# A change to a kernel

A Trainium2 kernel in raw Bass. Each change is traced through the code before it is run; then its result is given, and at the end why.

## The inputs

From the reference program:

~~~python
D_MODEL = 1024
BATCH = 1
SEQ = 256
DEPTH = 2
N_EVEN = (DEPTH + 1) // 2
N_ODD = DEPTH // 2
RMS_EPS = 1e-6
A_HEADS = 8
A_KV_HEADS = 2
A_HEAD_DIM = 64
A_WINDOW = 128
B_HEADS = 4
B_KEY_DIM = 64
B_VAL_DIM = 128
B_GATE_RANK = 16
B_GATE_TAU = 16.0
B_CHUNK = 64
C_HEADS = 8
C_HEAD_DIM = 128
C_BLOCK = 256
C_TOPK = 3
C_ROW_BLOCK = 128
REL_BUCKETS = 32
REL_MAX_DIST = 128
REL_HEADS = 8
MOE_GROUPS = 4
MOE_EXPERTS_PER_GROUP = 8
MOE_EXPERTS = MOE_GROUPS * MOE_EXPERTS_PER_GROUP
MOE_TOPK = 2
MOE_HIDDEN = 512
MOE_ROW_BLOCK = 128
EVEN_SPLITS = (A_HEADS * A_HEAD_DIM, A_KV_HEADS * A_HEAD_DIM, A_KV_HEADS * A_HEAD_DIM,
               B_HEADS * B_KEY_DIM, B_HEADS * B_KEY_DIM, B_HEADS * B_VAL_DIM,
               B_HEADS * B_VAL_DIM, B_GATE_RANK)
EVEN_IN = sum(EVEN_SPLITS)
EVEN_MIX = A_HEADS * A_HEAD_DIM + B_HEADS * B_VAL_DIM
ODD_MIX = C_HEADS * C_HEAD_DIM
DEPTH_2 = 1
NSA_HEADS = 8
NSA_KV_GROUPS = 2
NSA_HEAD_DIM = 64
CMP_LEN = 32
CMP_STRIDE = 16
def setup_inputs(seed=0):
    out = dict(first_inputs(seed))
    for name, value in second_inputs(seed + 1).items():
        if name != "x":
            out[name + "_2"] = value
    return out
def setup_inputs(seed=0):
    import zlib
    import numpy as np
    out = dict(_drawn_inputs(seed))
    spreads = {}
    factors = {'a_q_norm': 3.801,
     'a_k_norm': 2.677,
     'a_sinks': 3.364,
     'c_q_norm': 8.0,
     'c_k_norm': 5.949,
     'moe_b_group': 4.232,
     'moe_b_expert': 3.59,
     'attn_norm_2': 5.194,
     'cmp_pos_2': 28.352,
     'hg_norm_2': 32.728,
     'ffn_norm_2': 11.629,
     'b_grp_2': 9.439,
     'b_rtr_2': 35.191,
     'final_norm_2': 26.838}
    for name, (base, spread) in spreads.items():
        noise = np.random.default_rng([zlib.crc32(name.encode()), seed]).standard_normal(out[name].shape)
        drawn = base * np.exp(spread * noise) if base else spread * noise
        out[name] = jnp.asarray(drawn.astype(out[name].dtype))
    for name, factor in factors.items():
        out[name] = (out[name] * factor).astype(out[name].dtype)
    return out
~~~

## The kernel

This version passes the check below. Parts that the changes do not touch are left out, as marked.

~~~python
import math
import concourse.bass as bass
from concourse import mybir
F32 = mybir.dt.float32
I32 = mybir.dt.int32
ALU = mybir.AluOpType
ACT = mybir.ActivationFunctionType
AX = mybir.AxisListType
P = 128
TOK = 256
TILES = TOK // P
D = 1024
DC = D // P
E = 32
FF = 512
GROUPS = 4
PER_GROUP = 8
BLOCK = 64
SEATS = BLOCK // TILES
PICKS = 2 * P
# ... lines 21 to 29 left out
LEVELS = (32, 16, 8, 4, 2, 1)
ROPE_DIM = 16
ROPE_THETA = 500000.0
CMP_LEN, CMP_STRIDE = 32, 16
N_CMP = (TOK - CMP_LEN) // CMP_STRIDE + 1
# ... lines 35 to 38 left out
    def sem(self, name):
        self.sems.append(self.nc.alloc_semaphore(name=f"{self.name}_{name}"))
        return self.sems[-1]
# ... lines 42 to 47 left out
class Chain:
    def __init__(self, eng, sem):
        self.eng, self.sem, self.n = eng, sem, 0
    def __call__(self, ins):
        self.n += 1
        ins.then_inc(self.sem, 1)
        self.eng.wait_ge(self.sem, self.n)
# ... lines 55 to 60 stand in the diff
                       (mem["rt"][:, :, GROUPS:], w_rtr.rearrange("(p c) n -> p c n", p=P)),
                       (mem["rb"][:, 0:GROUPS], b_grp.partition_broadcast(P)),
# ... lines 63 to 82 stand in the diff
    def prefetch(self, sp):
        self.load_router(sp)
        for u in range(2):
            self.load_up(sp, u, u, 0)
            self.load_down(sp, u, u, 0)
def expert_stage(nc, stage, experts, x, h, hT, gate1, scale2, shift2, gate2, norm_w, consts, mem, ps, x_banks, turn_banks, following=None, store=None,
                 opens=False):
    sem = stage.sem
    rt, rb = mem["rt"], mem["rb"]
    ident, tri, ones, iota, order = (consts[k] for k in ("ident", "tri", "ones", "iota", "order"))
    small = mem["small"]
    slots, comb, nsteps, starts = mem["slots"], mem["comb"], mem["nsteps"], mem["starts"]
    selw, sorted_x = mem["selw"], mem["sorted_x"]
# ... lines 96 to 105 stand in the diff
    bank_acc, bank_H, bank_T, bank_G, bank_Y = ps[0:4], ps[4], ps[5], ps[6], ps[7]
    rt_landed, w1_landed, w3_landed, w2_landed = experts.rt_landed, experts.w1_landed, experts.w3_landed, experts.w2_landed
    out_made, x_kept, squared, root_asked, root_done, root_ready, rows_ready = (
        sem(n) for n in ("out_made", "x_kept", "squared", "root_asked", "root_done", "root_ready", "rows_ready"))
    x_turned, xT_act, xT_dve, weights_ready, offset_done = (sem(n) for n in ("x_turned", "xT_act", "xT_dve", "weights_ready", "offset"))
    logits_done, picked, placed, counted, steps_ready = sem("logits"), sem("picked"), sem("placed"), sem("counted"), sem("steps")
    exp_done, exp_asked = sem("exp_done"), sem("exp_asked")
    sel_built, selw_built, gathered, sorted_act, sorted_dve = (sem(n) for n in ("sel_built", "selw_built", "gathered", "sorted_act", "sorted_dve"))
    starts_ready, xw_ready, first_dve = sem("starts"), sem("xw"), sem("first_dve")
    sel_turned, selT_copied = sem("sel_turned"), sem("selT_copied")
    w1_used, up_done, silu_done, hm_ready, turned, hT_copied = (
        sem("w1_used"), sem("up"), sem("silu"), sem("hm"), sem("turned"), sem("hT_copied"))
    down_done, dve_step = sem("down"), sem("dve_step")
    y_copied = [sem("y_act"), sem("y_dve")] if gate2 is None else [sem("y_gated")]
    scattered = [sem(f"scattered{b}") for b in range(4)]
    if store is not None:
        end_ready, stored = sem("end_ready"), sem("stored")
    if store is not None or opens:
# ... lines 124 to 129 left out
    RANK, FIRST, COUNT = (bank_T[:, i * TILES * E:(i + 1) * TILES * E] for i in range(3))
    PLACE, OFFSET = bank_Y[:, 0:TILES * E], bank_T[:, 0:NR]
    HALF = FF // 2
# ... lines 133 to 139 stand in the diff
    PAIRS = E // 2
    def steps(eng):
        return eng.value_load(nsteps[0:1, 0:1], min_val=1, max_val=ROUNDS)
    def wait_sorted(eng, n):
        eng.wait_ge((sorted_act, sorted_dve)[n % 2], n // 2 + 1)
    def sync(sp, loads=None):
        sp.wait_ge(out_made, 4)
# ... lines 147 to 166 stand in the diff
                refill(0, off)
            with sp.Fori(1, E // 6) as k:
                for off in range(6):
                    refill(k, off)
# ... lines 171 to 180 stand in the diff
        if following is not None:
            for n, freed in zip(range(following.AHEAD), (w1_used, up_done, down_done)):
                sp.wait_ge(freed, rounds * E)
                following.load(sp, n)
        if store is not None:
            sp.wait_ge(xw_ready, rounds * E + 1)
            loads(sp)
            for t in range(TILES):
                for c in range(2):
                    cols = slice(c * 512, (c + 1) * 512)
# ... lines 191 to 195 left out
        for half in range(2):
# ... lines 197 to 199 left out
    def tensor(pe):
# ... lines 201 to 211 left out
        for b in range(4):
            nc.tensor.matmul(bank_acc[b][:, :], ident[:, :], x[:, b // 2, (b % 2) * 512:(b % 2) * 512 + 512], start=True, stop=True)
# ... lines 214 to 217 left out
        m.then_inc(placed, 1)
# ... lines 219 to 222 left out
        for n, (t, c) in enumerate(GATHERS):
            if c == 0:
                pe.wait_ge(rows_ready, t + 1)
                pe.wait_ge(sel_built, t + 1)
# ... lines 227 to 247 stand in the diff
                m = nc.tensor.transpose(HT[:, c, :], hm[:, c::2], ident[:, :])
            m.then_inc(turned, 1)
        def down(e, slot, nth, fresh=False):
            pe.wait_ge(hT_copied, e + 1)
            if not fresh:
                for c in y_copied:
                    pe.wait_ge(c, e)
            pe.wait_ge(w2_landed[slot], nth * 16)
            for k in range(4):
                for half in range(2):
                    m = nc.tensor.matmul(bank_Y[64 * half:64 * half + 64, :],
                                         hTs[:, k % 2, (k // 2) * 64:(k // 2) * 64 + 64],
                                         experts.slots[slot][2][:, k, half * 512:half * 512 + 512],
                                         start=(k == 0), stop=(k == 3), skip_group_check=True)
# ... lines 262 to 277 stand in the diff
        rounds = steps(pe)
        with pe.Fori(0, rounds) as r:
# ... lines 280 to 333 stand in the diff
        return place(xw[:, 0, c, t * SEATS:(t + 1) * SEATS], XG[n % len(XG)][:, 0:SEATS], c)
    def all_columns(n, place):
        t, c = GATHERS[n]
        return place(sorted_x[:, c, t, 0:PICKS], XG[n % len(XG)], c)
    def first_window(eng_copy, t, chunks):
        return eng_copy(xw[:, 0, 0:chunks, t * SEATS:(t + 1) * SEATS], sorted_x[:, 0:chunks, t, 0:SEATS])
    def scalar(act):
# ... lines 341 to 344 left out
        def root(t):
            act.wait_ge(root_asked, t + 1)
            nc.scalar.activation(rs[:, t:t + 1], total[:, t:t + 1], ACT.Sqrt, scale=1.0 / D).then_inc(root_done, 1)
# ... lines 348 to 350 left out
        def scale_rows(t):
            act.wait_ge(root_ready, t + 1)
            nc.scalar.activation(h[:, t, :].rearrange("q (c p) -> q c p", c=DC), x[:, t, :].rearrange("q (p c) -> q c p", c=DC), ACT.Copy,
                                 scale=rs[:, t:t + 1]).then_inc(rows_ready, 1)
# ... lines 355 to 372 left out
        for n in range(0, len(GATHERS), 2):
            act.wait_ge(gathered, n + 1)
# ... lines 375 to 381 left out
        act.wait_ge(sorted_act, len(GATHERS) // 2)
        act.wait_ge(sorted_dve, len(GATHERS) // 2)
        act.wait_ge(starts_ready, 1)
        act.wait_ge(steps_ready, 1)
        rounds = steps(act)
# ... lines 387 to 391 left out
        with act.Fori(0, rounds) as r:
            def hidden(e, u, first=False):
                act.wait_ge(up_done, e + 1)
                if not first:
                    act.wait_ge(hm_ready, e)
                nc.scalar.activation(sil, H1[u], ACT.Silu).then_inc(silu_done, 1)
            def result(e, u):
                if gate2 is None:
                    act.wait_ge(down_done, e + 1)
                    copy_y(nc.scalar.copy, u, 0).then_inc(y_copied[0], 1)
# ... lines 402 to 407 left out
            with act.Fori(1, PAIRS - 1) as i:
# ... lines 409 to 415 left out
            hidden(r * E + (E - 1), 1)
            window(0, r * E + E)
# ... lines 418 to 424 stand in the diff
            act.wait_ge(end_asked, t + 1)
            nc.scalar.activation(rs[:, t:t + 1], total[:, t:t + 1], ACT.Sqrt, scale=1.0 / D).then_inc(end_root, 1)
        if opens:
# ... lines 428 to 435 left out
            nc.scalar.activation(h[:, 1, 512:], bank_acc[3], ACT.Copy, scale=rs[:, 1:2])
        elif store is None:
            for b in (1, 3):
                finished(b, rounds, act, nc.scalar.copy)
        else:
# ... lines 441 to 447 stand in the diff
                nc.scalar.activation(rs[:, t:t + 1], total[:, t:t + 1], ACT.Sqrt, scale=1.0 / D).then_inc(end_root, 1)
    def prepare(dve, link):
        dve.wait_ge(norm_w.landed, 16 * norm_w.marked)
        if scale2 is not None:
# ... lines 452 to 454 left out
        nc.vector.memset(floor, D * EPS)
        link(nc.vector.tensor_tensor(turned_rows, turned_rows, eye, ALU.mult))
        link(nc.vector.tensor_reduce(wT, turned_rows, AX.X, ALU.add))
        if shift2 is not None:
# ... lines 459 to 468 left out
    def vector(dve):
        link = Chain(dve, dve_step)
# ... lines 471 to 495 left out
        ask(1)
        keep_turned(1)
# ... lines 498 to 504 stand in the diff
            dve.wait_ge(offset_done, 1)
            link(nc.vector.tensor_tensor(rb, OFFSET, rb, ALU.add))
# ... lines 507 to 527 left out
        orders = order[:, 0:E].unsqueeze(1).to_broadcast([P, TILES, E])
# ... lines 529 to 541 left out
        link(nc.vector.tensor_tensor(oh2, keyed, bc(key2, E), ALU.is_equal))
        dve.sem_inc(picked, 1)
        nc.vector.tensor_tensor(gdiff, gl, bc(gmax, GROUPS), ALU.subtract)
# ... lines 545 to 555 stand in the diff
        seats = small[:, 3:5, :]
        dve.wait_ge(placed, 1)
        link(nc.vector.tensor_tensor(seats, picks, PLACE.unsqueeze(1).to_broadcast([P, 2, TILES * E]), ALU.mult))
        link(nc.vector.tensor_reduce(places, seats.rearrange("p k (t n) -> p (k t) n", t=TILES), AX.X, ALU.add))
        for t in range(TILES):
            link(nc.vector.tensor_scalar(sel[t], iota[:, 0:PICKS], places[:, t:t + 1], None, ALU.is_equal))
            nc.vector.scalar_tensor_tensor(sel[t], iota[:, 0:PICKS], places[:, TILES + t:TILES + t + 1], sel[t],
                                           ALU.is_equal, ALU.add).then_inc(sel_built, 1)
        def normed(out, rows, c):
            if shift2 is None:
                return nc.vector.tensor_scalar(out, rows, wT[:, c:c + 1], None, ALU.mult)
            return nc.vector.tensor_scalar(out, rows, wT[:, c:c + 1], shT[:, c:c + 1], ALU.mult, ALU.add)
        def keep_sorted(n):
            dve.wait_ge(gathered, n + 1)
# ... lines 570 to 592 left out
        base = by_tile(small[:, 3, :])
        link(nc.vector.tensor_tensor(keyed, oh1, oh2, ALU.add))
        link(nc.vector.scalar_tensor_tensor(base, by_tile(RANK), 1000.0, keyed, ALU.add, ALU.mult))
        for k in range(ROUNDS):
            m = nc.vector.tensor_scalar(slots[:, :, k * E:(k + 1) * E], base, 1000.0 + SEATS * k, None, ALU.subtract)
# ... lines 598 to 605 left out
        nc.vector.tensor_tensor(oh1, oh1, bc(w_b, E), ALU.mult)
        link(nc.vector.tensor_tensor(oh2, oh2, bc(w_a, E), ALU.mult))
        for k in range(ROUNDS):
# ... lines 609 to 614 stand in the diff
                q = r * PAIRS + i
                for u in range(2):
                    e = r * E + i * 2 + u
                    dve.wait_ge(silu_done, e + 1)
# ... lines 619 to 625 stand in the diff
                    dve.wait_ge(down_done, e + 1)
# ... lines 627 to 634 stand in the diff
                link(nc.vector.scalar_tensor_tensor(total[:, t:t + 1], halves[:, t, 0:1], halves[:, t, 1:2], floor, ALU.add, ALU.add))
                dve.sem_inc(end_asked, 1)
            def invert_end(t):
# ... lines 638 to 641 left out
            nc.vector.tensor_copy(x[:, 0, 0:512], bank_acc[0])
            ask_end(0)
            link(nc.vector.tensor_copy(x[:, 0, 512:], bank_acc[1]))
# ... lines 645 to 666 left out
        for landed in w1_landed:
# ... lines 668 to 678 left out
def host_constants():
# ... lines 680 to 686 left out
    c["iota"] = np.tile(np.arange(PICKS, dtype=f), (P, 1))
# ... lines 688 to 701 left out
    half = ROPE_DIM // 2
# ... lines 703 to 719 left out
        self.t, self.words, self.at = nc.alloc_sbuf_tensor("arena", [P, words], F32), words, 0
# ... lines 721 to 737 left out
MB = 512
class Modulation:
# ... lines 740 to 745 left out
    def slots(arena, n):
        return arena.take([n, DC, MB]), arena.take([n, MB], parts=1)
    def load(self, sp, slots, u, col, landed):
        cols = bass.ds(col, MB)
        sp.dma_start(slots[0][:, u], self.wv[:, :, cols]).then_inc(landed, 16)
        sp.dma_start(slots[1][:, u], self.b[:, cols]).then_inc(landed, 16)
    def accumulate(self, eng, slots, u, out, step, done):
        nc, wt = self.nc, slots[0][:, u]
        for k in range(DC):
            if k == 0:
                m = nc.vector.tensor_scalar(out, wt[:, 0, :], self.ccol[:, 0:1], None, ALU.mult)
            else:
                eng.wait_ge(step, done + k)
                m = nc.vector.scalar_tensor_tensor(out, wt[:, k, :], self.ccol[:, k:k + 1], out, ALU.mult, ALU.add)
            m.then_inc(step, 1)
        eng.wait_ge(step, done + DC)
        nc.vector.tensor_tensor(out[0:1, :], out[0:1, :], slots[1][:, u], ALU.add).then_inc(step, 1)
    def finisher(self, stage, blocks, banks, consts, to=None):
# ... lines 764 to 782 left out
class NormWeight:
    def __init__(self, stage, tile, sums):
        self.tile, self.landed, self.n, self.marked = tile, stage.sem("norm_w"), 0, 0
# ... lines 786 to 789 left out
    def fetch(self, sp, w_row, mark=False):
# ... lines 791 to 794 left out
    def wait(self, eng):
        eng.wait_ge(self.landed, 16 * self.n)
def start_stage(nc, c_vec, ccol, m, x, h, hT, x_dram, early, hot_dram, rel_bias, norm_sums, first_norm, blocks, first_items, arena, misc, banks,
                consts, quads):
    stage = Stage(nc, "start")
    sem = stage.sem
    mark = arena.at
    ident = consts["ident"]
    ORDER = (2, 0, 3, 1)
    HC, ROWS = DC // 2, 3 * DC
    slots = arena.take([len(ORDER), DC, MB])
    arena.at = misc
    part = arena.take([2, MB])
    hot, rb = arena.take([2, SKEW], parts=REL_BUCKETS + 1), arena.take([HEADS], parts=REL_BUCKETS + 1)
    crep, rows, cols = arena.take([DC, 32]), arena.take([P], parts=ROWS), arena.take([2, 3, DC])
    paired = arena.take([HEADS], parts=REL_BUCKETS + 1)
    assert arena.at <= misc + 5 * D
    arena.at = misc + 5 * D
# ... lines 813 to 817 left out
    landed = [sem(f"w{n}") for n in range(len(ORDER))]
    c_landed, c_ready, c_spread, early_landed, x_landed, rows_landed = (
        sem(n) for n in ("c", "silu", "c_spread", "early", "x", "rows"))
    masked, heads_paired, made, kept_act, kept_dve = (sem(n) for n in ("masked", "heads_paired", "made", "kept_act", "kept_dve"))
    rows_turned, summed, parted, column_made, column_kept = (
        sem(n) for n in ("rows_turned", "summed", "parted", "column_made", "column_kept"))
    squared, root_asked, root_done, scaled, x_turned, step = (sem(n) for n in ("sq", "ask", "root", "scaled", "x_turned", "dve"))
    with nc.Block() as block:
# ... lines 826 to 829 left out
        def _(sp):
            def load_block(n):
                sp.dma_start(slots[:, n], m.wv[:, :, ORDER[n] * MB:ORDER[n] * MB + MB]).then_inc(landed[n], 16)
# ... lines 833 to 835 left out
            sp.dma_start(rows[0:2 * DC], m.b[:, 0:2 * D].rearrange("o (r q) -> (o r) q", q=P)).then_inc(rows_landed, 16)
# ... lines 837 to 842 left out
        def _(pe):
# ... lines 844 to 862 left out
            pe.wait_ge(early_landed, 16 * (len(early) + 3))
# ... lines 864 to 886 left out
        def _(dve):
# ... lines 888 to 905 left out
            dve.wait_ge(early_landed, 16 * (len(early) + 3))
# ... lines 907 to 928 left out
        def _(act):
# ... lines 930 to 937 left out
            def partial(n):
# ... lines 939 to 941 left out
                nc.scalar.copy(part[:, n % 2], banks[n % 2]).then_inc(parted, 1)
# ... lines 943 to 961 left out
    arena.at = mark
    return stage, table
class SkewedBias:
# ... lines 965 to 967 left out
        self.kept, self.landed = [stage.sem(f"skew_kept{i}") for i in range(2)], [stage.sem(f"bias_landed{i}") for i in range(2)]
    def store(self, eng, table, i):
        eng.dma_start(self.scratch[i], table[:, i].unsqueeze(1).to_broadcast([HEADS, self.COPIES, SKEW])).then_inc(self.kept[i], 16)
    def wait_kept(self, eng, i):
        eng.wait_ge(self.kept[i], 16)
# ... lines 973 to 977 left out
    def wait(self, eng, i):
        eng.wait_ge(self.landed[i], 16 * P // self.COPIES)
def norm_stage(nc, tag, x, out, norm_w, scale, shift, outT=None, ident=None, banks=None, store=None,
               loads=None, ready_too=None, chunked=False):
    stage = Stage(nc, tag)
    sem = stage.sem
    w, ss, rs = norm_w.tile, norm_w.sums[:, 0], norm_w.sums[:, 1]
    squared, root_asked, root_done, step, ready, turned = (sem(n) for n in ("sq", "ask", "root", "dve", "ready", "turned"))
    kept = sem("kept")
    HC = DC // 2
    def part(ap, half):
# ... lines 989 to 991 left out
    def placed(ap, half):
# ... lines 993 to 1052 left out
def turn_stage(nc, tag, jobs, ident, banks):
    stage = Stage(nc, tag)
    sem = stage.sem
    pairs = [(src, w, i, min(2, n - i), dst) for src, w, n, dst in jobs for i in range(0, n, 2)]
    turned, copied = sem("turned"), [sem("copied_dve"), sem("copied_act")]
    with nc.Block() as block:
        @block.tensor
        def _(pe):
            for j, (src, w, i, m, dst) in enumerate(pairs):
                if j >= 8:
                    pe.wait_ge(copied[j % 2], (j - 8) // 2 + 1)
                for k in range(m):
                    for t in range(TILES):
                        last = nc.tensor.transpose(banks[j % 8][0:w, k * TOK + t * P:k * TOK + (t + 1) * P],
                                                   src[:, t, (i + k) * w:(i + k + 1) * w], ident[:, :])
                last.then_inc(turned, 1)
# ... lines 1069 to 1082 left out
class Columns:
    def __init__(self, nc, tag, w, kc, width, arena, at=None, slots=2):
        self.stage, self.w, self.kc, self.width, self.slots = Stage(nc, tag), w, kc, width, slots
        self.N = w.shape[1] // width
        self.wt = arena.take([slots, kc, width]) if at is None else arena.view([slots, kc, width], at, P)
        self.landed = [self.stage.sem(f"w{u}") for u in range(slots)]
    def load(self, sp, b, u):
        src = self.w[:, bass.ds(b * self.width, self.width)]
# ... lines 1091 to 1094 left out
def project_stage(nc, columns, inT, out, arena, banks, gate=None, add=False, ahead=None, tmp=None, side=None, first=None):
    stage = columns.stage
    sem = stage.sem
    mark = arena.at
    wt, width, kc, N = columns.wt, columns.width, columns.kc, columns.N
    landed, row_done, copied, step = columns.landed, sem("row"), [sem("copied0"), sem("copied1")], sem("dve")
# ... lines 1101 to 1113 left out
    with nc.Block() as block:
# ... lines 1115 to 1154 left out
        def _(dve):
# ... lines 1156 to 1164 left out
            else:
                dve.sem_inc(copied[1], 2)
                def body(b, i, u):
                    dve.wait_ge(row_done, i * 2 + (u + 1))
                    for t in range(TILES):
# ... lines 1170 to 1174 left out
                        else:
                            nc.vector.tensor_tensor(tmp[:, t], src, at(gate, t, b), ALU.mult).then_inc(step, 1)
# ... lines 1177 to 1180 left out
    arena.at = mark
def project_beside_stage(nc, columns, inT, out, arena, banks, modulation, blocks):
    stage = columns.stage
    sem = stage.sem
    mark = arena.at
    wt, width, kc, N, SLOTS = columns.wt, columns.width, columns.kc, columns.N, columns.slots
    landed, row_done, copied = columns.landed, sem("row"), [sem("copied0"), sem("copied1")]
# ... lines 1188 to 1235 left out
    arena.at = mark
def head_norm_stage(nc, tag, jobs, arena, finish=None, loads=None, gated=None):
    stage = Stage(nc, tag)
    sem = stage.sem
# ... lines 1240 to 1245 left out
    landed, root_asked, root_done, step = sem("w"), sem("ask"), sem("root"), sem("dve")
# ... lines 1247 to 1296 left out
    arena.at = mark
def attend_stage(nc, tag, jobs, ident, arena, psum, side=None, bias_wait=None):
    stage = Stage(nc, tag)
    sem = stage.sem
# ... lines 1301 to 1308 left out
    scores, scaled, maxed, probs, turned, pt_copied, outs, written, step, astep = (sem(n) for n in names)
# ... lines 1310 to 1427 left out
    arena.at = mark
GLA_HEADS, GLA_K, GLA_V, GLA_RANK = 4, 64, 128, 16
HG_HEADS, HG_K, HG_V = 4, 128, 128
def decay_stage(nc, tag, abT, up, brow, landed, g, consts, arena, banks):
    stage = Stage(nc, tag)
    sem = stage.sem
# ... lines 1434 to 1436 left out
    made, absolute, logged, step, astep = (sem(n) for n in ("z", "abs", "log", "dve", "act"))
# ... lines 1438 to 1463 left out
    arena.at = mark
def gla_stage(nc, tag, g, qT, kT, k, v, out, consts, arena, psum, banks):
    stage = Stage(nc, tag)
    sem = stage.sem
# ... lines 1468 to 1474 left out
    sums, exps, decayed, attn, masked, upd, states, outs, step = (
        sem(n) for n in ("sums", "exps", "decayed", "attn", "masked", "upd", "states", "outs", "dve"))
    Bs, Rs = banks[0][:, :].rearrange("p (f n) -> p f n", f=FC), banks[1][:, :].rearrange("p (t n) -> p t n", t=TILES)
    def U(c, rows, f):
        at = (c // 2) * FC * GLA_V + f * GLA_V
# ... lines 1480 to 1487 left out
                m = nc.tensor.matmul(Rs[:, t, :], consts["after"][:, :], g[:, t, :], start=True, stop=True)
# ... lines 1489 to 1554 left out
    arena.at = mark
# ... lines 1556 to 1560 left out
        self.landed, self.sig, self.asked, self.exped, self.made, self.step = (
            stage.sem(n) for n in ("lb", "sig", "lb_asked", "lb_exp", "f_made", "f_dve"))
# ... lines 1563 to 1576 left out
        link = Chain(dve, self.step)
# ... lines 1578 to 1591 left out
def hgrn_stage(nc, tag, g, qT, kT, k, v, out, consts, arena, banks):
    stage = Stage(nc, tag)
    sem = stage.sem
# ... lines 1595 to 1601 left out
    sums, exps, decayed, upd, asked, exped, split, level, added, states, outs, step = (
        sem(n) for n in ("sums", "exps", "decayed", "upd", "asked", "exped", "split", "level", "added", "states", "outs", "dve"))
    collected = sem("collected")
    flat = lambda ap: ap.rearrange("p h n -> p (h n)")
    with nc.Block() as block:
# ... lines 1607 to 1613 left out
                m = nc.tensor.matmul(banks[2 + t][:, :], consts["after"][:, :], g[:, t, :], start=True, stop=True)
# ... lines 1615 to 1659 left out
        def _(dve):
# ... lines 1661 to 1705 left out
            last = len(LEVELS)
# ... lines 1707 to 1722 left out
    arena.at = mark
def rope_stage(nc, tag, jobs, arena):
    stage = Stage(nc, tag)
    step = stage.sem("dve")
    mark = arena.at
    half = ROPE_DIM // 2
# ... lines 1729 to 1745 left out
    arena.at = mark
def compress_stage(nc, tag, inT, pos, w_k, w_v, kcT, vc, consts, arena, banks, beside):
    stage = Stage(nc, tag)
    sem = stage.sem
# ... lines 1750 to 1755 left out
    landed, turned, added, made, roped, back, step = (sem(n) for n in ("w", "turned", "added", "made", "roped", "back", "dve"))
# ... lines 1757 to 1770 left out
            nc.tensor.transpose(banks[0][0:hd, 0:CMP_LEN], prow, consts["ident"][0:CMP_LEN, 0:CMP_LEN]).then_inc(turned, 1)
# ... lines 1772 to 1779 left out
                m = nc.tensor.transpose(banks[2][0:hd, g * 64:g * 64 + N_CMP], kc[:, g, :], consts["ident"][0:N_CMP, 0:N_CMP])
# ... lines 1781 to 1807 left out
    arena.at = mark
# ... lines 1809 to 1813 left out
        self.stage, self.loads, self.inputs, self.AHEAD = Stage(nc, tag), loads, inputs, ahead
        self.wt = [arena.view([DC * 512], at, P) for at in places]
        self.landed = [self.stage.sem(f"w{u}") for u in range(self.SLOTS)]
# ... lines 1817 to 1819 left out
        src = self.loads[n]
        kc, width = src.shape[0] // P, src.shape[1]
        rows = "(p c) n -> p c n" if n < self.inputs else "(c p) n -> p c n"
        sp.dma_start(self.tile(n, kc, width), src.rearrange(rows, p=P)).then_inc(self.landed[n % self.SLOTS], 16)
# ... lines 1824 to 1828 left out
        self.landed, self.n = stage.sem("open_cols"), 0
# ... lines 1830 to 1841 left out
        self.stage, self.slots, self.sources = Stage(nc, tag), slots, sources
        self.landed = [self.stage.sem(f"block{u}") for u in range(len(slots))]
        self.slot, self.nth = {}, {}
# ... lines 1845 to 1854 left out
def second_mixer_stage(nc, ring, done, x, h, hT, w, opening, norm_w, consts, arena, psum, banks, plan, final_norm, store):
    stage = ring.stage
    sem = stage.sem
    mark = arena.at
    ident, upto, after = consts["ident"], consts["upto"], consts["after"]
    half = ROPE_DIM // 2
# ... lines 1861 to 1883 left out
    PAIRS = CMP_LEN // 2
# ... lines 1885 to 1888 left out
    arena.at = here
# ... lines 1890 to 1908 left out
        sem(n) for n in ("pos_turned", "c_turned", "added", "c_made", "c_roped", "kc_turned"))
    kd_ready, ks_turned, kw_turned, ks_copied, kw_copied, kc_copied = (
        sem(n) for n in ("kd_ready", "ks_turned", "kw_turned", "ks_copied", "kw_copied", "kc_copied"))
# ... lines 1912 to 1916 left out
        sem(n) for n in ("scores", "scaled", "maxed", "probs", "normed", "turned", "pt_copied", "outs", "o_kept"))
    upd, asked, level_exp, split, level, added_up, ready, hg_outs = (
        sem(n) for n in ("upd", "asked", "level_exp", "split", "level", "collected", "ready", "hg_outs"))
    squared, root_asked, root_done, hg_normed, hg_turned, hg_copied = (
        sem(n) for n in ("squared", "root_asked", "root_done", "hg_normed", "hg_turned", "hg_copied"))
    sig_merge, wz_ready, silu_done = sem("sig_merge"), sem("wz"), sem("silu")
    brn_made, brn_kept, brh_made, mix_ready, mix_turned, mix_copied, step = (
        sem(n) for n in ("brn_made", "brn_kept", "brh_made", "mix_ready", "mix_turned", "mix_copied", "dve"))
    x_turned, open_act, open_dve, open_squared, open_asked, open_rooted, open_ready = (
        sem(n) for n in ("x_turned", "open_act", "open_dve", "open_sq", "open_ask", "open_root", "open_ready"))
    UNITS = [(t, s, branch) for t in range(TILES) for s in range(2) for branch in range(3)]
    S = psum[:, 1024:2048].rearrange("p (i n) -> p i n", i=4)
# ... lines 1929 to 1934 left out
    with nc.Block() as block:
# ... lines 1936 to 1964 left out
        def _(pe):
# ... lines 1966 to 2118 left out
            for t in range(TILES):
                for hd in range(HG_HEADS):
                    for c in (2 * t, 2 * t + 1):
                        part = slice(64 * (c % 2), 64 * (c % 2) + 64)
                        nc.tensor.matmul(banks[6 + t][part, hd * HG_V:(hd + 1) * HG_V], A[part, hd * TILES + t, :],
                                         hi[part, t, hd * HG_V:(hd + 1) * HG_V], start=(hd == 0), stop=(c == 0), skip_group_check=True)
                for hd in range(HG_HEADS):
                    for c in (2 * t, 2 * t + 1):
                        if c:
                            part = slice(64 * (c % 2), 64 * (c % 2) + 64)
# ... lines 2129 to 2489 left out
    arena.at = mark
# ... lines 2491 to 2500 left out
    stage = blocks.stage
    sem = stage.sem
    mark = arena.at
    ident, upto, after = consts["ident"], consts["upto"], consts["after"]
    N = 2320
    W, FC = GLA_HEADS * GLA_K, 2
    experts = plan[2]
# ... lines 2508 to 2511 left out
    sinks, wq, wk, wo, up, brow, quads = (w[n] for n in ("sinks", "q_norm", "k_norm", "out_norm", "up", "bias", "quads"))
# ... lines 2513 to 2516 left out
    arena.at = FIRST_ROWS
# ... lines 2518 to 2523 left out
    part, btile = arena.take([2, MB]), arena.take([2, 2, MB])
# ... lines 2525 to 2540 left out
        sem(n) for n in ("k_squared", "q_squared", "root_asked", "root_done", "q_ready", "kd_ready"))
    qb_turned, qb_copied, q_turned, q_copied, kd_turned, kd_copied, ab_turned, ab_copied = (
        sem(n) for n in ("qb_turned", "qb_copied", "q_turned", "q_copied", "kd_turned", "kd_copied", "ab_turned", "ab_copied"))
# ... lines 2544 to 3616 left out
def kernel(**inputs):
# ... lines 3618 to 3627 left out
    for name, a in host_constants().items():
        arrays[f"const_{name}_dram"] = a
        consts[name] = nc.dram_tensor(f"const_{name}_dram", a.shape, _mybir.dt.from_np(a.dtype), kind="ExternalInput").ap()
# ... lines 3631 to 3634 left out
~~~

## The check

Each version is built for the chip and then run in the instruction-level simulator with its race detector on. The run must end, and the outputs must be finite and agree with the reference within bounds. A version can fail by a data race, a semaphore race, a deadlock, NaN or inf, wrong values, a read of memory that it has not written, or a refusal by the build. The simulator fills memory that was never written with NaN and refuses most reads of bytes that still belong to an earlier tile.

## Change 1, to the kernel above

~~~diff
--- before.py
+++ after.py
@@ -55,6 +55,8 @@
 class Experts:
     SLOTS = 3
     LOADS = tuple(len(range(slot, E, 3)) for slot in range(3))
+    SPARE = 3
+    LOADS_W1 = tuple(1 + len(range(4 + slot, E, 3)) for slot in range(3))
     def __init__(self, stage, mem, extra, w_grp, b_grp, w_rtr, b_rtr, w1, w3, w2):
         self.mem = mem
         self.router = ((mem["rt"][:, :, 0:GROUPS], w_grp.rearrange("(p c) n -> p c n", p=P)),
@@ -63,20 +65,32 @@
                        (mem["rb"][:, GROUPS:], b_rtr.partition_broadcast(P)))
         self.slots = [(mem["w1b"][:, u], mem["w3b"][:, u], mem["w2b"][:, u]) for u in range(2)] + [extra]
         self.rt_landed = stage.sem("router_landed")
+        self.spare_landed = stage.sem("spare_landed")
         self.w1_landed, self.w3_landed, self.w2_landed = ([stage.sem(f"{w}_landed{u}") for u in range(3)]
                                                           for w in ("w1", "w3", "w2"))
         ups = lambda w: w.rearrange("(j two) (p c) n -> two j p c n", two=2, p=P)
         self.w1, self.w3 = ups(w1), ups(w3)
-        self.w2 = w2.rearrange("(j two) (half p c) n -> two j p half c n", two=2, half=2, p=P)
+        self.w1_of, self.w3_of = (w.rearrange("e (p c) n -> e p c n", p=P) for w in (w1, w3))
+        self.w2_of = w2.rearrange("e (p k) n -> e p k n", p=P)
+        self.w2 = w2.rearrange("(j two) (p k) n -> two j p k n", two=2, p=P)
     def load_w1(self, sp, slot, u, pair):
         sp.dma_start(self.slots[slot][0], self.w1[u, pair]).then_inc(self.w1_landed[slot], 16)
     def load_w3(self, sp, slot, u, pair):
         sp.dma_start(self.slots[slot][1], self.w3[u, pair]).then_inc(self.w3_landed[slot], 16)
+    def load_spare(self, sp, half, place):
+        src = self.w1[self.SPARE % 2, self.SPARE // 2][:, half * 4:half * 4 + 4]
+        sp.dma_start(place.rearrange("p t n -> p (t n)").rearrange("p (c n) -> p c n", c=4), src).then_inc(self.spare_landed, 16)
+    def load_w1_of(self, sp, slot, e):
+        sp.dma_start(self.slots[slot][0], self.w1_of[e]).then_inc(self.w1_landed[slot], 16)
+    def load_w3_of(self, sp, slot, e):
+        sp.dma_start(self.slots[slot][1], self.w3_of[e]).then_inc(self.w3_landed[slot], 16)
+    def load_down_of(self, sp, slot, e):
+        sp.dma_start(self.slots[slot][2], self.w2_of[e]).then_inc(self.w2_landed[slot], 16)
     def load_up(self, sp, slot, u, pair):
         self.load_w1(sp, slot, u, pair)
         self.load_w3(sp, slot, u, pair)
     def load_down(self, sp, slot, u, pair):
-        sp.dma_start(self.slots[slot][2].rearrange("p (half c) n -> p half c n", half=2), self.w2[u, pair]).then_inc(self.w2_landed[slot], 16)
+        sp.dma_start(self.slots[slot][2], self.w2[u, pair]).then_inc(self.w2_landed[slot], 16)
     def load_router(self, sp):
         for dst, src in self.router:
             sp.dma_start(dst, src).then_inc(self.rt_landed, 16)
@@ -96,10 +110,10 @@
     flat_hT = hT.rearrange("p c n -> p (c n)")
     xT = flat_hT.rearrange("p (t c n) -> p t c n", t=TILES, c=DC)
     sel = [flat_hT[:, t * D:t * D + PICKS] for t in range(TILES)]
-    y = flat_hT[:, 0:D].rearrange("p (two n) -> p two n", two=2)
+    y = flat_hT[:, 0:D].rearrange("p (u n) -> p u n", u=2)
     hm, sil, hTs, selT = (flat_hT[:, D + 256 * i:D + 256 * (i + 1)] for i in range(4))
     hTs = hTs.rearrange("p (c n) -> p c n", c=2)
-    selT = selT.rearrange("p (t n) -> p t n", t=TILES)
+    selT = selT.rearrange("p (u n) -> p u n", u=2)
     xw, row = mem["xw"], norm_w.tile
     cols, halves, total, rs, floor = norm_w.cols, norm_w.halves, norm_w.total, norm_w.root, norm_w.floor
     wT, shT = cols[:, 0], cols[:, 1]
@@ -133,7 +147,7 @@
     H1 = [bank[:, 0:HALF] for bank in (bank_H, bank_G)]
     H3 = [bank[:, HALF:FF] for bank in (bank_H, bank_G)]
     HT = bank_T[:, 0:256].rearrange("p (c n) -> p c n", c=2)
-    ST = bank_T[:, 256:512].rearrange("p (t n) -> p t n", t=2)
+    ST = bank_T[:, 256:512].rearrange("p (u n) -> p u n", u=2)
     XG = [bank[:, 0:PICKS] for bank in (bank_G, bank_H, bank_Y)]
     DIRECT = DC - 2
     GATHERS = [(t, c) for t in range(TILES) for c in range(DC)]
@@ -147,20 +161,27 @@
         experts.load_up(sp, 2, 0, 1)
         sp.wait_ge(x_kept, 4)
         experts.load_down(sp, 2, 0, 1)
+        sp.wait_ge(rows_ready, TILES)
+        sp.wait_ge(placed, 1)
+        experts.load_spare(sp, 0, x)
         sp.wait_ge(steps_ready, 1)
+        sp.wait_ge(gathered, len(GATHERS))
+        experts.load_spare(sp, 1, h)
         rounds = steps(sp)
         with sp.Fori(0, rounds) as r:
+            def refill_w1(k, off):
+                early = isinstance(k, int) and k == 0 and off <= experts.SPARE + 3
+                sp.wait_ge(w1_used, r * E + k * 6 + (off - 3 if early else off - 2))
+                experts.load_w1_of(sp, (off - 1) % 3, k * 6 + off)
+            def refill_w3(k, off):
+                sp.wait_ge(up_done, r * E + k * 6 + (off - 2))
+                experts.load_w3_of(sp, off % 3, k * 6 + off)
             def refill_down(k, off):
                 sp.wait_ge(down_done, r * E + k * 6 + (off - 2))
-                experts.load_down(sp, off % 3, off % 2, k * 3 + off // 2)
-            def refill_up(k, off):
-                slot, u, pair, done = off % 3, off % 2, k * 3 + off // 2, r * E + k * 6 + (off - 2)
-                sp.wait_ge(w1_used, done)
-                experts.load_w1(sp, slot, u, pair)
-                sp.wait_ge(up_done, done)
-                experts.load_w3(sp, slot, u, pair)
+                experts.load_down_of(sp, off % 3, k * 6 + off)
             def refill(k, off):
-                refill_up(k, off)
+                refill_w1(k, off + 1)
+                refill_w3(k, off)
                 if not (isinstance(k, int) and k * 6 + off == 3):
                     refill_down(k, off - 1)
             for off in range(3, 6):
@@ -171,10 +192,12 @@
             last = E // 6
             refill(last, 0)
             refill_down(last, 0)
-            refill_up(last, 1)
+            refill_w3(last, 1)
             refill_down(last, 1)
             with sp.If(rounds > r + 1):
                 sp.wait_ge(down_done, r * E + E)
+                experts.load_spare(sp, 0, x)
+                experts.load_spare(sp, 1, h)
                 for slot, u, pair in ((0, 0, 0), (1, 1, 0), (2, 0, 1)):
                     experts.load_up(sp, slot, u, pair)
                     experts.load_down(sp, slot, u, pair)
@@ -227,21 +250,26 @@
             if n >= len(XG):
                 wait_sorted(pe, n - len(XG))
             nc.tensor.matmul(XG[n % len(XG)], h[:, t, c * P:(c + 1) * P], sel[t], start=True, stop=True).then_inc(gathered, 1)
-        def up(w, out, landed, used, u, slot, nth):
-            pe.wait_ge(landed[slot], nth * 16)
+        spare = [part.rearrange("p t n -> p (t n)")[:, c * FF:(c + 1) * FF] for part in (x, h) for c in range(4)]
+        def up(w, out, landed, used, u, nth):
+            pe.wait_ge(landed, nth * 16)
             for c in range(DC):
                 for half in range(2):
-                    m = nc.tensor.matmul(out[64 * half:64 * half + 64, :], xw[:, u, c, :],
-                                         w[:, c, half * HALF:(half + 1) * HALF],
+                    m = nc.tensor.matmul(out[64 * half:64 * half + 64, :].rearrange("p (q c) -> p q c", c=2), xw[:, u, c, :],
+                                         w[c].rearrange("p (q half c) -> p half q c", half=2, c=2)[:, half],
                                          start=(c == 0), stop=(c == DC - 1), skip_group_check=True)
             m.then_inc(used, 1)
-        def up_first(e, u, slot, nth, fresh=False):
+        def up_first(e, u, place, fresh=False):
+            slot, nth = place
             pe.wait_ge(xw_ready, e + 1)
             if not fresh:
                 pe.wait_ge(hm_ready, e - 1)
-            up(experts.slots[slot][0], H1[u], w1_landed, w1_used, u, slot, nth)
+            if slot is None:
+                up(spare, H1[u], experts.spare_landed, w1_used, u, nth)
+            else:
+                up([experts.slots[slot][0][:, c] for c in range(DC)], H1[u], w1_landed[slot], w1_used, u, nth)
         def up_second(u, slot, nth):
-            up(experts.slots[slot][1], H3[u], w3_landed, up_done, u, slot, nth)
+            up([experts.slots[slot][1][:, c] for c in range(DC)], H3[u], w3_landed[slot], up_done, u, nth)
         def turn(e):
             pe.wait_ge(hm_ready, e + 1)
             for c in range(2):
@@ -262,16 +290,17 @@
             m.then_inc(down_done, 1)
         def turn_sel(q):
             pe.wait_ge(selw_built, q + 1)
-            for t in range(TILES):
-                m = nc.tensor.transpose(ST[:, t, :], selw[:, t, :], ident[:, :])
+            for u in range(2):
+                m = nc.tensor.transpose(ST[:, u, :], selw[:, u, :], ident[:, :])
             m.then_inc(sel_turned, 1)
-        def scatter(q):
+        def scatter(e, u, q):
             for c in y_copied:
-                pe.wait_ge(c, q * 2 + 2)
+                pe.wait_ge(c, e + 1)
             pe.wait_ge(selT_copied, q + 1)
-            for t in range(TILES):
-                for half in range(2):
-                    nc.tensor.matmul(bank_acc[2 * t + half][:, :], selT[:, t, :], y[:, half, :], start=False, stop=False,
+            for half in range(2):
+                for t in range(TILES):
+                    rows = slice(64 * half + SEATS * t, 64 * half + SEATS * (t + 1))
+                    nc.tensor.matmul(bank_acc[2 * t + half][:, :], selT[rows, u, :], y[rows, u, :], start=False, stop=False,
                                      skip_group_check=True).then_inc(scattered[2 * t + half], 1)
         pe.wait_ge(first_dve, 1)
         pe.wait_ge(steps_ready, 1)
@@ -280,54 +309,66 @@
             base = r * E
             def turn_of(k, off):
                 return off % 3, r * experts.LOADS[off % 3] + k * 2 + (off // 3 + 1)
+            def first_of(k, off):
+                if isinstance(k, int) and k * 6 + off == experts.SPARE:
+                    return None, r * 2 + 2
+                slot = off if isinstance(k, int) and k * 6 + off < experts.SPARE else (off - 1) % 3
+                nth = 1 if isinstance(k, int) and k * 6 + off < experts.SPARE else k * 2 + ((off + 2) // 3)
+                return slot, r * experts.LOADS_W1[slot] + nth
             def step(k, off):
-                e = base + (k * 6 + off)
+                e, first = base + (k * 6 + off), isinstance(k, int) and k == 0
                 slot, nth = turn_of(k, off)
                 before = turn_of(k, off - 1) if off else turn_of(k - 1, 5)
-                u, second = off % 2, isinstance(k, int) and k * 6 + off == 1
-                up_first(e, u, slot, nth, second)
+                u, second = off % 2, first and off == 1
                 q = r * PAIRS + (k * 3 + off // 2)
+                up_first(e, u, first_of(k, off), second)
                 if u == 0:
-                    turn_sel(q - 1)
-                elif not second:
                     pe.wait_ge(selT_copied, q)
                 turn(e - 1)
                 up_second(u, slot, nth)
-                if u == 1 and not second:
-                    scatter(q - 1)
+                if not second:
+                    scatter(e - 2, u, q - 1)
+                if u == 1:
+                    pe.wait_ge(hT_copied, e)
+                    turn_sel(q)
                 down(e - 1, *before, second)
-            up_first(base, 0, *turn_of(0, 0), True)
+            up_first(base, 0, first_of(0, 0), True)
             up_second(0, *turn_of(0, 0))
             for off in range(1, 6):
                 step(0, off)
             with pe.Fori(1, E // 6) as k:
                 for off in range(6):
                     step(k, off)
-            last, q = E // 6, r * PAIRS + (PAIRS - 1)
-            step(last, 0)
+            last, q, end = E // 6, r * PAIRS + (PAIRS - 1), base + (E - 1)
+            up_first(end - 1, 0, first_of(last, 0))
             pe.wait_ge(selT_copied, q)
-            scatter(q - 1)
-            turn(base + (E - 2))
-            down(base + (E - 2), *turn_of(last, 0))
-            up_first(base + (E - 1), 1, *turn_of(last, 1))
+            turn(end - 2)
+            up_second(0, *turn_of(last, 0))
+            down(end - 2, *turn_of(last - 1, 5))
+            turn(end - 1)
+            scatter(end - 3, 0, q - 1)
+            scatter(end - 2, 1, q - 1)
+            pe.wait_ge(hT_copied, end)
+            turn_sel(q)
+            down(end - 1, *turn_of(last, 0))
+            up_first(end, 1, first_of(last, 1))
             up_second(1, *turn_of(last, 1))
-            turn_sel(q)
-            turn(base + (E - 1))
-            down(base + (E - 1), *turn_of(last, 1))
-            scatter(q)
+            scatter(end - 1, 0, q)
+            turn(end)
+            down(end, *turn_of(last, 1))
+            scatter(end, 1, q)
         if opens:
             pe.wait_ge(end_rows, 2)
             for half, bank in enumerate((bank_H, bank_T)):
                 for c in range(4):
                     nc.tensor.transpose(bank[:, c * P:(c + 1) * P], h[:, 0, 4 * half + c::DC], ident[:, :])
     def copy_y(eng_copy, u, half):
-        return eng_copy(y[BLOCK * u:BLOCK * (u + 1), half, :], bank_Y[64 * half:64 * half + 64, :])
-    def gate_y(u, half):
         rows = slice(64 * half, 64 * half + 64)
-        return nc.vector.tensor_tensor(y[BLOCK * u:BLOCK * (u + 1), half, :], bank_Y[rows, :],
-                                       gate2[rows, half * 512:half * 512 + 512], ALU.mult)
+        return eng_copy(y[rows, u, :], bank_Y[rows, :])
+    def gate_y(u):
+        return nc.vector.tensor_tensor(y[:, u, :], bank_Y, gate2[:, 0:512], ALU.mult)
     def finished(b, rounds, eng, eng_copy):
-        eng.wait_ge(scattered[b], rounds * PAIRS)
+        eng.wait_ge(scattered[b], rounds * E)
         eng_copy(x[:, b // 2, (b % 2) * 512:(b % 2) * 512 + 512], bank_acc[b][:, :])
     def first_columns(n, place):
         t, c = GATHERS[n]
@@ -418,7 +459,7 @@
             result(r * E + (E - 2), 0)
             result(r * E + (E - 1), 1)
         def square_end(b):
-            act.wait_ge(scattered[b], rounds * PAIRS)
+            act.wait_ge(scattered[b], rounds * E)
             nc.scalar.activation(h[:, b // 2, (b % 2) * 512:(b % 2 + 1) * 512], bank_acc[b], ACT.Square,
                                  accum_out=halves[:, b // 2, b % 2:b % 2 + 1]).then_inc(end_squared, 1)
         def root_end(t):
@@ -441,7 +482,7 @@
             nc.scalar.preload_act_table(ACT.Sqrt)
             for t in range(TILES):
                 for c in range(2):
-                    act.wait_ge(scattered[2 * t + c], rounds * PAIRS)
+                    act.wait_ge(scattered[2 * t + c], rounds * E)
                     nc.scalar.activation(h[:, t, c * 512:(c + 1) * 512], bank_acc[2 * t + c], ACT.Square,
                                          accum_out=halves[:, t, c:c + 1]).then_inc(end_squared, 1)
                 act.wait_ge(end_asked, t + 1)
@@ -498,7 +539,6 @@
         invert(1)
         nc.vector.memset(slots[:, :, ROUNDS * E:], -1000.0)
         nc.vector.memset(comb[:, :, ROUNDS * E:], 0.0)
-        nc.vector.memset(selw, 0.0)
         nc.vector.memset(starts, 0)
         link(nc.vector.memset(sorted_x[:, :, :, PICKS:], 0.0))
         if shift2 is not None:
@@ -545,11 +585,11 @@
         link(nc.vector.tensor_tensor(scalars[:, 40:42], m2, m1, ALU.subtract))
         dve.sem_inc(exp_asked, 1)
         def build(q):
-            for t in range(TILES):
-                for u in range(2):
+            for u in range(2):
+                for t in range(TILES):
                     g = q * 2 + u
-                    at = BLOCK * u + SEATS * t
-                    m = nc.vector.tensor_scalar(selw[:, t, at:at + SEATS], iota[:, 0:SEATS],
+                    at = selw[:, u].rearrange("p (half t s) -> p half t s", half=2, t=TILES)[:, :, t]
+                    m = nc.vector.tensor_scalar(at, iota[:, 0:SEATS].unsqueeze(1).to_broadcast([P, 2, SEATS]),
                                                 slots[:, t, bass.ds(g, 1)], comb[:, t, bass.ds(g, 1)],
                                                 ALU.is_equal, ALU.mult)
             return m
@@ -609,6 +649,8 @@
             m = nc.vector.tensor_tensor(comb[:, :, k * E:(k + 1) * E], oh1, oh2, ALU.add)
         link(m)
         build(0).then_inc(selw_built, 1)
+        if gate2 is not None:
+            link(nc.vector.tensor_copy(gate2[64:128, 0:512], gate2[64:128, 512:1024]))
         rounds = steps(dve)
         with dve.Fori(0, rounds) as r:
             with dve.Fori(0, PAIRS) as i:
@@ -619,7 +661,7 @@
                     nc.vector.tensor_tensor(hm, sil, H3[u], ALU.mult).then_inc(hm_ready, 1)
                     dve.wait_ge(turned, e + 1)
                     nc.vector.tensor_copy(hTs, HT).then_inc(hT_copied, 1)
-                    if u == 1:
+                    if u == 0:
                         dve.wait_ge(sel_turned, q + 1)
                         nc.vector.tensor_copy(selT, ST).then_inc(selT_copied, 1)
                         build(q + 1).then_inc(selw_built, 1)
@@ -627,8 +669,7 @@
                     if gate2 is None:
                         copy_y(nc.vector.tensor_copy, u, 1).then_inc(y_copied[1], 1)
                     else:
-                        gate_y(u, 0)
-                        gate_y(u, 1).then_inc(y_copied[0], 1)
+                        gate_y(u).then_inc(y_copied[0], 1)
         if opens:
             def ask_end(t):
                 dve.wait_ge(end_squared, 2 * t + 2)
~~~

### Trace

1. Hunks in order.
 - `Experts`: `SPARE`, `LOADS_W1`, `spare_landed`, per-expert views `w1_of/w3_of/w2_of`. `w2` changes from `(half p c)` to `(p k)`.
 - Views: `y` becomes [row, u, n], `selT` and `ST` become per `u`.
 - `sync`: expert 3's w1 goes into `x` and `h`; w1 slot rotation and refill waits change; the next-round reload gains the spare.
 - PE: `up` takes strided columns; `scatter` runs once per expert with K=32; `turn_sel` moves to odd steps; the tail is rewritten.
 - `copy_y`, `gate_y`, and `scattered` totals (`rounds * E`).
 - DVE: `selw` memset removed, `build` writes both halves, gate2's upper half is moved, the `selT` copy happens at `u == 0`.

2. w1 rotation. Experts 0, 1, 2 use slots 0, 1, 2; 3 is spare; from 4 the slot is (e-1)%3. `LOADS_W1` = 1+10, 1+9, 1+9 = 11, 10, 10, and with the spare that is 32. `first_of`: e=4 gives slot 0, nth 6//3=2; e=6 (k=1, off=0) slot 2, nth 2; e=7 slot 0, nth 3; e=9 slot 2, nth 3; e=30 slot 2, nth 10; e=31 slot 0, nth 11. Every one equals the count of loads by then.

3. w1 refills. `refill(k, off)` loads e+1 through `refill_w1(k, off + 1)`: 4, 5, 6 in the first trips, 7 to 30 in the loop, 31 at `refill(last, 0)`. Is the slot free? e=4, 5, 6 replace 0, 1, 2 and wait `off - 3` = 1, 2, 3 (`early` holds up to off 6). e=7 replaces 4 and waits 5; e=31 replaces 28 and waits 29. The count is the replaced expert's own `w1_used`, and matmuls complete in program order.

4. w3 and w2. `refill_w3` covers 3 to 31 waiting `off - 2`, so e=3 waits for one `up_done`. `refill_down(k, off - 1)` covers 3 to 29, then 30 and 31. Slots stay e%3, as `turn_of` expects. SP's order w1(e+1), w3(e), w2(e-1) waits on PE steps e-2, e-3 and e-3 or earlier; none needs a load queued behind it, so no cycle closes.

5. Spare into `x`: does anyone still read it? The bank_acc identity matmuls read `x` before `m.then_inc(placed, 1)` on PE. `scale_rows` reads it and increments `rows_ready`; the square feeding its root came earlier. SP waits `rows_ready` 2 and `placed` 1. `h` is read by the gathers; SP waits `gathered` 16. Size: 4*512 = 2048 words, equal to TILES*D. `w1[1, 1]` is expert 3. PE waits `spare_landed` at (2r+2)*16, both halves. A reload follows `down_done` = r*E+E, after every up.

6. The end of the stage overwrites `x` and `h`. Those writes follow `scattered` of `rounds * E`, which PE reaches after its spare matmuls. The residual sits in bank_acc already, so losing `x` does not hurt the sum.

7. Column order. H column 2q+c of half is w1 column 4q+2*half+c. `turn` takes `hm[:, c::2]`, so hTs[q, c, 64*half+row] is hidden 4q+2*half+c. `down` at k uses c=k%2, half=k//2, that is 4q+k, and `(p k)` puts row 4p+k there. w3 gets the same order through `up`. Shapes are [64,128,2] against [128,128,2].

8. `selw`. With the memset gone, is any column unwritten? Half 2 × t 2 × s 32 = 128 columns; for each u and t, `at` is [P,2,32] over both halves, so all 128 are written before `selw_built`. The memset was unlinked, so the chain count does not move.

9. Scatter meaning. y[64*half+32t+s, u] is seat 32t+s, output columns of half; selT[same row, u, token] is tile t's selection. The K=32 product lands in bank_acc[2t+half]: right rows, right columns. Row starts are 0, 32, 64, 96, which the Trainium skill's tensor page lists as tile positions.

10. Row tiles and banks: the PSUM page warns that two row tiles in one bank at once collide. Rows 0, 32, 64, 96 go to banks 0, 2, 1, 3, always the same pairing, so no two row tiles share a bank. The full-K identity writes lie far earlier.

11. First trips, r=0. Step 1: up_first(1), turn(0), up_second(1), wait `hT_copied` 1, turn_sel(0), down(0). DVE at e=0 copies hTs, waits `sel_turned` 1, copies selT, builds pair 1, waits `down_done` 1. PE reaches down(0) without needing selT, so no deadlock. Step 2 waits `selT_copied` 1 before turn(1) rewrites bank_T; then scatter(0) waits y ≥ 1. Step 3 scatters expert 1, then turn_sel(1).

12. Is `selT` overwritten under a scatter? DVE copies pair q after `sel_turned` q+1, and PE issues turn_sel(q) after scatter(2q-2) and scatter(2q-1). Ordered. `y[:, u]` for e is written after `down_done` e+1; scatter(e-2) precedes down(e). Ordered. ST against the DVE read of HT: `pe.wait_ge(hT_copied, e)` stands between.

13. Tail, base 0, q=15. up_first(30), wait selT 15, turn(29), up_second(30), down(29) at slot 2 nth 10, turn(30), scatter(28), scatter(29), wait `hT_copied` 31, turn_sel(15), down(30), up_first(31), up_second(31), scatter(30) with selT 16 and y ≥ 31, turn(31), down(31), scatter(31). DVE at 29 needs down(29), issued; at 30 it needs turn(30) and turn_sel(15), both before down(30). ACT's hidden(31) needs `up_done` 32, ahead of scatter(30); its result(30) needs `down_done` 31, also ahead. ACT's window lines are left out; up at 30 and 31 and down at 30 are printed and do not wait on scatter(30). Each scattered semaphore gets 32 per round, matching `rounds * E`.

14. gate2. The old code indexed it per row half, so all partitions hold both halves. Rows 64 to 127 now receive columns 512:1024 in 0:512, linked before the loop. `gate_y` reads one PSUM and one SBUF operand over 512 columns, legal on VectorE. The old two-half form wrote the same products. `copy_y` keeps ACT on partitions 0-63 and DVE on 64-127: different quadrants.

15. Next round: selw for q=16 is built at e=30; slots 0-2 and the spare reload after the last down; counts add 11, 10, 10 and 2. The closing `following.load` waits still see `rounds * E` of each semaphore.

16. No fault was found. The riskiest new access is the DMA of w1 into live `x`, closed by `sp.wait_ge(rows_ready, TILES)` with `sp.wait_ge(placed, 1)`; next is the moved turn_sel, closed by `pe.wait_ge(hT_copied, e)`. Residual doubt lies in left-out readers of `x`, `h` or gate2. The forecast is a pass.

Verdict before the run: it passes the check (chance of passing: 85 in 100).

### Result

The version passed the check. It also gave the right result on a Trainium2 chip.

## Why change 1 passed

A near version failed with a data race:

~~~text
PsumBankConflict: PSUM bank conflict (core 0): PE WRITE(psum) and the earlier DVE READ(psum) both use PSUM bank 5, partitions 0-31, and nothing orders them: the earlier instruction is DVE instruction #208 and engine PE is only synchronized with DVE instructions through #207.
Prior Instruction I-3102 : DVE TensorCopy wait:S[l0_moe_turned]>=R[DVE_tmp_3097] out=[dt.float32@hT_set+1536:[[2048, 128], [1, 256]]] in=[dt.float32@psum_set+2560:[[4096, 128], [1, 256]]]  update:S[l0_moe_hT_copied]++1
[cut]
~~~

From that version to this one:

~~~diff
--- before.py
+++ after.py
@@ -323,4 +323,6 @@
                 q = r * PAIRS + (k * 3 + off // 2)
                 up_first(e, u, first_of(k, off), second)
+                if u == 0:
+                    pe.wait_ge(selT_copied, q)
                 turn(e - 1)
                 up_second(u, slot, nth)
@@ -328,4 +330,5 @@
                     scatter(e - 2, u, q - 1)
                 if u == 1:
+                    pe.wait_ge(hT_copied, e)
                     turn_sel(q)
                 down(e - 1, *before, second)
@@ -339,4 +342,5 @@
             last, q, end = E // 6, r * PAIRS + (PAIRS - 1), base + (E - 1)
             up_first(end - 1, 0, first_of(last, 0))
+            pe.wait_ge(selT_copied, q)
             turn(end - 2)
             up_second(0, *turn_of(last, 0))
@@ -345,4 +349,5 @@
             scatter(end - 3, 0, q - 1)
             scatter(end - 2, 1, q - 1)
+            pe.wait_ge(hT_copied, end)
             turn_sel(q)
             down(end - 1, *turn_of(last, 0))
~~~

The easiest place to break was the moved `turn_sel(q)`. It now runs in the same odd step as `turn(e - 1)`. `HT` is `bank_T[:, 0:256]` and `ST` is `bank_T[:, 256:512]`: disjoint columns of one bank. After `turn(e - 1)`, DVE reads `HT` with `nc.vector.tensor_copy(hTs, HT)`, and PE must not write `ST` until that copy ends. `pe.wait_ge(hT_copied, e)` orders this; in the tail `pe.wait_ge(hT_copied, end)` does.

The near version lacks both. Its message gives the DVE side: a TensorCopy of 256 columns that waits on `l0_moe_turned` and updates `l0_moe_hT_copied`, so the `HT` read. The PE instruction is not named. It is likely `turn_sel`'s transpose: PE is synchronized through #207, likely the `hm` product that `turn` waits for, and the copy is #208. The wait inside `down` comes only after `turn_sel`.

The deciding rule, in the message and on the PSUM page, goes by bank and quadrant, not by address. By that page a real overlap of PE write and VectorE read raises an error on the chip; the near version there: not run. The `selT_copied` waits guard the other direction, the `ST` read against `turn`; the message does not concern them.

The trace in hindsight. The forecast was right. Step 12 decided it: "ST against the DVE read of HT: `pe.wait_ge(hT_copied, e)` stands between", with step 13 carrying the tail's wait for 31. Step 14's "so all partitions hold both halves" goes beyond the old code, which shows only columns 0:512 read on rows 0 to 63 and 512:1024 on rows 64 to 127; the new code needs no more than that. Recounted: w1 loads 11 + 10 + 10 plus the spare make 32; expert 31 is slot 0's eleventh; scatters 0 to 27 in `step` plus four in the tail make 32. Step 16 put the spare DMA into `x` first and the moved `turn_sel` second; the near run shows a failure at the second. Steps 5, 6 and 13 leaned on left-out readers of `x`, `h` and ACT's window lines, and step 16 named gate2 as well; the pass settles those for the check, and the chip's right result agrees.

To carry over. When a PE write is moved next to another write into the same PSUM bank, check for a wait on the completion of each DVE read of that bank, even at disjoint columns; a wait on an earlier DVE instruction does not cover a later read.
